# Restructured PE stage for the PEER query products and key scores, with unused semaphores and constants tidied

A Trainium2 kernel in raw Bass, reviewed for correctness before it was run.

## The reference

~~~python
import jax, jax.numpy as jnp
from jax import lax
import numpy as np
D_MODEL = 1024
BATCH = 1
SEQ = 512
DEPTH = 1
N_META = 16
BLOCK_Q = 128
EPS = 1e-6
ROPE_THETA = 10000.0
ATT_HEADS = 8
Q_LORA = 256
KV_LORA = 128
QK_NOPE = 64
QK_ROPE = 32
V_HEAD = 64
D_ATT = ATT_HEADS * V_HEAD
D_CONV = D_MODEL - D_ATT
CONV_WIDTH = 3
D_MIX = D_ATT + D_CONV
IN_COLS = Q_LORA + KV_LORA + QK_ROPE + 3 * D_CONV
PEER_HEADS = 8
N_KEYS = 128
N_EXPERTS = N_KEYS * N_KEYS
D_KEY = 256
PEER_TOPK = 16
PEER_BLOCK = 64
kernel_name = 'hymba_mla_shortconv_peer_layer'
def rms_norm(x, g):
    xf = x.astype(jnp.float32)
    y = xf * lax.rsqrt(jnp.mean(xf * xf, axis=-1, keepdims=True) + EPS)
    return (y * g.astype(jnp.float32)).astype(x.dtype)
def rope_tables(L):
    inv = 1.0 / (ROPE_THETA ** (jnp.arange(0, QK_ROPE, 2, dtype=jnp.float32) / QK_ROPE))
    ang = jnp.arange(L, dtype=jnp.float32)[:, None] * inv[None, :]
    return jnp.cos(ang), jnp.sin(ang)
def apply_rope(x, cos, sin):
    xf = x.astype(jnp.float32)
    x1, x2 = xf[..., :QK_ROPE // 2], xf[..., QK_ROPE // 2:]
    return jnp.concatenate([x1 * cos - x2 * sin, x1 * sin + x2 * cos], axis=-1).astype(x.dtype)
def mla_attention(c_q, c_kv, k_rope, q_norm_g, w_uq, kv_norm_g, w_ukv, cos, sin):
    B, L, _ = c_q.shape
    q = jnp.einsum('blr,rf->blf', rms_norm(c_q, q_norm_g), w_uq).reshape(B, L, ATT_HEADS, QK_NOPE + QK_ROPE)
    q_nope = q[..., :QK_NOPE]
    q_rope = apply_rope(q[..., QK_NOPE:], cos[None, :, None], sin[None, :, None])
    kv = jnp.einsum('blr,rf->blf', rms_norm(c_kv, kv_norm_g), w_ukv).reshape(B, L, ATT_HEADS, QK_NOPE + V_HEAD)
    k_nope, v = kv[..., :QK_NOPE], kv[..., QK_NOPE:]
    k_rope = apply_rope(k_rope, cos[None], sin[None])
    q = jnp.concatenate([q_nope, q_rope], axis=-1)
    k = jnp.concatenate([k_nope, jnp.broadcast_to(k_rope[:, :, None], (B, L, ATT_HEADS, QK_ROPE))], axis=-1)
    scale = (QK_NOPE + QK_ROPE) ** -0.5
    n_blk = L // BLOCK_Q
    q_blocks = q.reshape(B, n_blk, BLOCK_Q, ATT_HEADS, QK_NOPE + QK_ROPE).swapaxes(0, 1)
    k_pos = jnp.arange(L)
    neg = jnp.finfo(jnp.float32).min
    def one_block(args):
        qb, i = args
        s = jnp.einsum('bqhd,bkhd->bhqk', qb, k).astype(jnp.float32) * scale
        q_pos = i * BLOCK_Q + jnp.arange(BLOCK_Q)
        s = jnp.where(k_pos[None, :] <= q_pos[:, None], s, neg)
        p = jax.nn.softmax(s, axis=-1).astype(v.dtype)
        return jnp.einsum('bhqk,bkhd->bqhd', p, v)
    out = lax.map(one_block, (q_blocks, jnp.arange(n_blk)))
    return out.swapaxes(0, 1).reshape(B, L, D_ATT)
def short_conv(b_gate, c_gate, u, conv_w, conv_b):
    z = c_gate * u
    zp = jnp.pad(z, ((0, 0), (CONV_WIDTH - 1, 0), (0, 0)))
    L = z.shape[1]
    conv = conv_b + conv_w[0] * zp[:, 0:L] + conv_w[1] * zp[:, 1:L + 1] + conv_w[2] * zp[:, 2:L + 2]
    return b_gate * conv
def peer_ffn(x, w_query, keys1, keys2, u, v):
    B, L, _ = x.shape
    q = jnp.einsum('bld,df->blf', x, w_query).reshape(B, L, PEER_HEADS, 2, D_KEY // 2)
    s1 = jnp.einsum('blhd,nd->blhn', q[..., 0, :], keys1).astype(jnp.float32)
    s2 = jnp.einsum('blhd,nd->blhn', q[..., 1, :], keys2).astype(jnp.float32)
    v1, i1 = lax.top_k(s1, PEER_TOPK)
    v2, i2 = lax.top_k(s2, PEER_TOPK)
    cand = (v1[..., :, None] + v2[..., None, :]).reshape(B, L, PEER_HEADS, PEER_TOPK * PEER_TOPK)
    best, flat = lax.top_k(cand, PEER_TOPK)
    expert = (jnp.take_along_axis(i1, flat // PEER_TOPK, axis=-1) * N_KEYS
              + jnp.take_along_axis(i2, flat % PEER_TOPK, axis=-1))
    gate = jax.nn.softmax(best, axis=-1).astype(x.dtype)
    n_blk = L // PEER_BLOCK
    def blockify(a):
        return a.reshape(B, n_blk, PEER_BLOCK, *a.shape[2:]).swapaxes(0, 1)
    def one_block(args):
        xb, eb, gb = args
        ue = u[eb]
        ve = v[eb]
        act = jax.nn.gelu(jnp.einsum('bthkd,btd->bthk', ue, xb))
        return jnp.einsum('bthk,bthkd->btd', gb * act, ve)
    out = lax.map(one_block, (blockify(x), blockify(expert), blockify(gate)))
    return out.swapaxes(0, 1).reshape(B, L, D_MODEL)
def setup_inputs(seed: int = 0) -> dict:
    key = jax.random.key(seed)
    ks = jax.random.split(key, 24)
    f32 = jnp.float32
    def nrm(k, shape, scale):
        return jax.random.normal(k, shape, f32) * scale
    def gain(k, shape):
        return 1.0 + 0.02 * jax.random.normal(k, shape, f32)
    return {
        'x': nrm(ks[0], (BATCH, SEQ, D_MODEL), 1.0),
        'meta_tokens': nrm(ks[1], (N_META, D_MODEL), 1.0),
        'norm1_g': gain(ks[2], (DEPTH, D_MODEL)),
        'w_in': nrm(ks[3], (DEPTH, D_MODEL, IN_COLS), D_MODEL ** -0.5),
        'q_norm_g': gain(ks[4], (DEPTH, Q_LORA)),
        'w_uq': nrm(ks[5], (DEPTH, Q_LORA, ATT_HEADS * (QK_NOPE + QK_ROPE)), Q_LORA ** -0.5),
        'kv_norm_g': gain(ks[6], (DEPTH, KV_LORA)),
        'w_ukv': nrm(ks[7], (DEPTH, KV_LORA, ATT_HEADS * (QK_NOPE + V_HEAD)), KV_LORA ** -0.5),
        'conv_w': nrm(ks[8], (DEPTH, CONV_WIDTH, D_CONV), CONV_WIDTH ** -0.5),
        'conv_b': nrm(ks[9], (DEPTH, D_CONV), 0.01),
        'attn_out_g': gain(ks[10], (DEPTH, D_ATT)),
        'conv_out_g': gain(ks[11], (DEPTH, D_CONV)),
        'w_out': nrm(ks[12], (DEPTH, D_MIX, D_MODEL), D_MIX ** -0.5),
        'norm2_g': gain(ks[13], (DEPTH, D_MODEL)),
        'peer_w_query': nrm(ks[14], (DEPTH, D_MODEL, PEER_HEADS * D_KEY), D_MODEL ** -0.5),
        'peer_keys1': nrm(ks[15], (DEPTH, N_KEYS, D_KEY // 2), (D_KEY // 2) ** -0.5),
        'peer_keys2': nrm(ks[16], (DEPTH, N_KEYS, D_KEY // 2), (D_KEY // 2) ** -0.5),
        'peer_u': nrm(ks[17], (DEPTH, N_EXPERTS, D_MODEL), D_MODEL ** -0.5),
        'peer_v': nrm(ks[18], (DEPTH, N_EXPERTS, D_MODEL), PEER_HEADS ** -0.5),
        'final_g': gain(ks[19], (D_MODEL,)),
    }
def reference(x, meta_tokens, norm1_g, w_in, q_norm_g, w_uq, kv_norm_g, w_ukv, conv_w, conv_b,
              attn_out_g, conv_out_g, w_out, norm2_g, peer_w_query, peer_keys1, peer_keys2,
              peer_u, peer_v, final_g):
    B, S, _ = x.shape
    L = N_META + S
    L_pad = -(-L // BLOCK_Q) * BLOCK_Q
    meta = jnp.broadcast_to(meta_tokens[None].astype(x.dtype), (B, N_META, D_MODEL))
    h = jnp.concatenate([meta, x], axis=1)
    h = jnp.pad(h, ((0, 0), (0, L_pad - L), (0, 0)))
    cos, sin = rope_tables(L_pad)
    o1 = Q_LORA
    o2 = o1 + KV_LORA
    o3 = o2 + QK_ROPE
    o4 = o3 + D_CONV
    o5 = o4 + D_CONV
    for l in range(DEPTH):
        hn = rms_norm(h, norm1_g[l])
        p = jnp.einsum('bld,df->blf', hn, w_in[l])
        c_q, c_kv, k_rope = p[..., :o1], p[..., o1:o2], p[..., o2:o3]
        b_gate, c_gate, u = p[..., o3:o4], p[..., o4:o5], p[..., o5:]
        attn = mla_attention(c_q, c_kv, k_rope, q_norm_g[l], w_uq[l], kv_norm_g[l], w_ukv[l], cos, sin)
        conv = short_conv(b_gate, c_gate, u, conv_w[l], conv_b[l])
        mixed = jnp.concatenate([rms_norm(attn, attn_out_g[l]), rms_norm(conv, conv_out_g[l])], axis=-1)
        h = h + jnp.einsum('blf,fd->bld', mixed, w_out[l])
        h = h + peer_ffn(rms_norm(h, norm2_g[l]), peer_w_query[l], peer_keys1[l], peer_keys2[l],
                         peer_u[l], peer_v[l])
    return rms_norm(h, final_g)[:, N_META:L]
_drawn_inputs = setup_inputs
def setup_inputs(seed=0):
    import zlib
    import numpy as np
    out = dict(_drawn_inputs(seed))
    spreads = {}
    factors = {'q_norm_g': 3.458,
     'conv_b': 4.998,
     'attn_out_g': 9.913,
     'conv_out_g': 10.423,
     'norm2_g': 9.596,
     'final_g': 8.05}
    for name, (base, spread) in spreads.items():
        noise = np.random.default_rng([zlib.crc32(name.encode()), seed]).standard_normal(out[name].shape)
        drawn = base * np.exp(spread * noise) if base else spread * noise
        out[name] = __import__('jax').numpy.asarray(drawn.astype(out[name].dtype))
    for name, factor in factors.items():
        out[name] = (out[name] * factor).astype(out[name].dtype)
    return out
~~~

## The kernel before

This version passed the check below.

Parts that the change does not touch are left out, as marked.

~~~python
from contextlib import ExitStack
import concourse.bass as bass
import numpy as np
from concourse import mybir
D = 1024
T = 512
META = 16
L = T + META
KD = D // 128
EPS = 1e-6
HEADS, NOPE, ROPE, VDIM = 8, 64, 32, 64
QL, KVL = 256, 128
DC = 512
NK = 128
TOPK = 16
QT = T // 128
SCALE = float(NOPE + ROPE) ** -0.5
NEG = -3.0e38
N_IN = 17
N_OUT = 8
WRING = 4
PHEADS = 8
WIDE = 4
NCAND = WIDE * TOPK + (TOPK - WIDE) * 4
ADV = 10
EARLY = 6
SOLO = ADV - EARLY
CHUNKS = NK // 2
HALF = 64
GROUP = 8
SLOTS = 4
GROUPS = HALF // GROUP
WARM_UPS = 8
WARM_COLUMNS = 256
J_PARTS = (slice(0, 16), slice(16, NK))
GSCALE = 4096.0
G1, GQ, GKV, GA, GC, G2, GF, CW, CB, NVEC = 0, 8, 10, 11, 15, 19, 27, 35, 47, 51
def hymba_peer_kernel(nc, xT, metaT, vecs, consts, rope, w_tiles, w_uq, w_ukv, keysT, w_query, uT, v, yT):
    f32, f32r, f16, u32 = mybir.dt.float32, mybir.dt.float32r, mybir.dt.float16, mybir.dt.uint32
    ALU, ACT, AX = mybir.AluOpType, mybir.ActivationFunctionType, mybir.AxisListType
    gates_dram = nc.dram_tensor("gates_dram", (T // HALF, 128, NK, HALF), f32, kind="Internal").ap()
    gates_of = gates_dram.rearrange("q i j t -> i q j t")
    v_tiles = v.rearrange("(i j) d -> i j d", j=NK)
    ctx = ExitStack()
    with ctx:
        def sb(stack, name, shape, dt=f32):
            return stack.enter_context(nc.sbuf_tensor(name, shape, dt))
        const = sb(ctx, "const", [128, 3 * 128])
        ident, iota, ones = const[:, 0:128], const[:, 128:256], const[:, 256:384]
        vec = sb(ctx, "vec", [128, NVEC])
        eps = sb(ctx, "eps", [128, 1])
        early = ExitStack()
        qr_in = sb(early, "qr_in", [128, 4, T])
        wuq_t = sb(early, "wuq_t", [128, 8, 2, 128])
        early.close()
        acc = sb(ctx, "acc", [128, KD, T])
        front = ExitStack()
        normed = ExitStack()
        h_hi = sb(normed, "h_hi", [128, KD, L], f32r)
        h_lo = sb(normed, "h_lo", [128, KD, L], f32r)
        normed.close()
        m_hi = sb(front, "m_hi", [128, KD, T], f32r)
        m_lo = sb(front, "m_lo", [128, KD, T], f32r)
        spare = sb(front, "spare", [128, 2 * KD * META])
# ... lines 65 to 81 left out
        negmax = sb(front, "negmax", [128, HEADS * QT])
        xn_f = sb(front, "xn_f", [128, 2, T])
        r_in = sb(front, "r_in", [128, 2, L])
        proj = ExitStack()
# ... lines 86 to 138 left out
        pick = sb(gatep, "pick", [128, 4, T], f16)
        iotas = sb(gatep, "iotas", [128, NK, GROUP], f16)
        gatep.close()
        v_raw = sb(main, "v_raw", [128, 2, D])
# ... lines 143 to 153 left out
        bank = [ctx.enter_context(nc.psum_tensor(f"bank{p}", [128, 1024], f32)) for p in range(4)]
# ... lines 155 to 162 left out
        def sem(name):
            return ctx.enter_context(nc.semaphore(name))
        x_loaded = [sem(f"x_loaded{k}") for k in range(4)]
        meta_loaded, vec_loaded, const_loaded, causal_loaded, rope_loaded = (
            sem("meta_loaded"), sem("vec_loaded"), sem("const_loaded"), sem("causal_loaded"), sem("rope_loaded"))
        wuq_loaded, wukv_loaded, keys_loaded = sem("wuq_loaded"), sem("wukv_loaded"), sem("keys_loaded")
        w_loaded = [sem(f"w_loaded{s}") for s in range(WRING)]
        raw_loaded = [sem("raw_loaded0"), sem("raw_loaded1")]
        v_loaded = sem("v_loaded")
        gate_loaded = [sem("gate_loaded0"), sem("gate_loaded1")]
        stage_stored = [[sem(f"stage_stored_j{p}_{s}") for s in range(2)] for p in range(2)]
        y_stored = sem("y_stored")
        sq_ready, sq_summed, sum_ready, root_ready = sem("sq_ready"), sem("sq_summed"), sem("sum_ready"), sem("root_ready")
        sq_model_ready, sq_added = sem("sq_model_ready"), sem("sq_added")
        rstd_ready, norm_applied = sem("rstd_ready"), sem("norm_applied")
        eps_set, zeros_set = sem("eps_set"), sem("zeros_set")
        tile_done, in_taken, copied, conv_ready, resid_ready = (
            sem("tile_done"), sem("in_taken"), sem("copied"), sem("conv_ready"), sem("resid_ready"))
        h_hi_ready, h_lo_ready = sem("h_hi_ready"), sem("h_lo_ready")
        blk_ready, blk_hi, blk_lo = sem("blk_ready"), sem("blk_hi"), sem("blk_lo")
        wt_hi, wt_lo = sem("wt_hi"), sem("wt_lo")
        krope_ready, qrope_ready = sem("krope_ready"), sem("qrope_ready")
        scores_ready, bias_ready, probs_ready, probs_scaled = (
            sem("scores_ready"), sem("bias_ready"), sem("probs_ready"), sem("probs_scaled"))
        pt_ready, pt_copied, pv_ready, pv_copied = sem("pt_ready"), sem("pt_copied"), sem("pv_ready"), sem("pv_copied")
        xf_ready, xhi_ready, xlo_ready, xlo_pool_ready = (
            sem("xf_ready"), sem("xhi_ready"), sem("xlo_ready"), sem("xlo_pool_ready"))
        hi_ready, lo_ready, prod_done, prod_taken = sem("hi_ready"), sem("lo_ready"), sem("prod_done"), sem("prod_taken")
        first_loaded, first_hi, first_lo, first_done = (
            sem("first_loaded"), sem("first_hi"), sem("first_lo"), sem("first_done"))
        keyscore_done, keyscore_copied, keyscore_taken = sem("keyscore_done"), sem("keyscore_copied"), sem("keyscore_taken")
        hit_ready, hit_weighed = sem("hit_ready"), sem("hit_weighed")
        shifted, exps_ready, choice_ready = sem("shifted"), sem("exps_ready"), sem("choice_ready")
        pick_done, pick_copied = sem("pick_done"), sem("pick_copied")
        iotas_ready, pgate_ready, plo_ready = sem("iotas_ready"), sem("pgate_ready"), sem("plo_ready")
        onehot_hi_ready, onehot_lo_ready = sem("onehot_hi_ready"), sem("onehot_lo_ready")
        gmat_done, gmat_staged = sem("gmat_done"), sem("gmat_staged")
        w_ready, whi_ready, wlo_ready, vhi_ready, vlo_ready = (
            sem("w_ready"), sem("whi_ready"), sem("wlo_ready"), sem("vhi_ready"), sem("vlo_ready"))
        out_done, out_free = sem("out_done"), sem("out_free")
        y_ready = sem("y_ready")
        dve_step, act_step, pool_step = sem("dve_step"), sem("act_step"), sem("pool_step")
        passed = {e: sem(f"passed_{e}") for e in ("act", "dve")}
        def wait_apart(eng, name, s, value):
            eng.wait_ge(s, value)
            eng.sem_inc(passed[name], 1)
        def wait_taken(eng, n):
            if n < N_IN:
                eng.wait_ge(in_taken, n + 1)
            else:
                eng.wait_ge(copied, n - N_IN + 1)
        N_QKV = 17
        N_PROJ = N_IN + N_QKV
        NORM1, NORMQ, NORMKV, NORMC, NORMA, NORM2, NORMF = range(7)
        SQ_FROM = {NORMQ: 0, NORMKV: 2, NORMC: 3, NORMA: 7}
        SQ_COUNT = {NORMQ: 2, NORMKV: 1, NORMC: 4, NORMA: 4}
        MODEL_NORMS = (NORM1, NORM2, NORMF)
        def sq_model_slot(n, k):
            return (fin_sq[:, k % 2, :] if n == NORMF else sq_model[:, k % 2, 0:T] if n == NORM2 else sq_model[:, k % 2, :])
        def total_of(n):
            return fin_total[:, :] if n == NORMF else total[:, 0:T] if n == NORM2 else total[:, :]
        N_ATT = HEADS * QT
        MIX_STEPS = [9, 11, 13, 15]
        SOLO_FROM = PHEADS + EARLY
        FIRST_AT, SECOND_AT = 6, 3
        POOL_BLOCKS = (0, 2, 4)
        LOOKUP_AFTER = [3, 4, 5, 7, 8, 10, 12, 13]
        def buffer_of(n):
            return 0 if SOLO_FROM <= n < SOLO_FROM + SOLO else n % 2
        def before(n):
            if not isinstance(n, int):
                return n - 2
            return max(m for m in range(n) if buffer_of(m) == buffer_of(n))
        def loads_until(n, b):
            if isinstance(n, int):
                return 16 * sum(buffer_of(m) == b for m in range(n + 1))
            return 8 * (n - b) + 16 * (1 - SOLO // 2 if b else 1 + SOLO // 2)
# ... lines 240 to 258 left out
        def _(sp):
# ... lines 260 to 282 left out
            def load_u(c, b):
                sp.wait_ge(lo_ready, before(c + PHEADS) + 1)
                sp.dma_start(raw[b][:, :, :, :], uT[bass.ds(c, 1)].rearrange("c p t k e -> (c p) t k e")).then_inc(raw_loaded[b], 16)
            def load_v(c):
# ... lines 287 to 293 left out
            for h in range(PHEADS):
                if h >= 2:
                    sp.wait_ge(lo_ready, h - 1)
                load_query(h)
                if h == 0:
                    sp.wait_ge(norm_applied, NORM2 + 1)
                    sp.dma_start(keys[:, :, :], keysT).then_inc(keys_loaded, 16)
            for c in range(EARLY):
                load_u(c, buffer_of(c + PHEADS))
            for i in range(SOLO + 1):
                c = EARLY + i
                if i:
                    sp.wait_ge(first_lo, i)
                else:
                    sp.wait_ge(lo_ready, before(c + PHEADS) + 1)
                sp.dma_start(raw[0][:, 0], uT[c, :, 0]).then_inc(first_loaded, 16)
                sp.wait_ge(lo_ready, before(c + PHEADS) + 1)
                sp.dma_start(raw[0][:, 1], uT[c, :, 1]).then_inc(raw_loaded[0], 16)
            wait_stored(sp, 0, (0,))
# ... lines 313 to 319 left out
            wait_stored(sp, 1)
            with sp.Fori(1, (CHUNKS - ADV) // 2) as i:
                for b in range(2):
                    load_u(2 * i + b + ADV, b)
                    load_v(2 * i + b)
                    load_gate(2 * i + b, b)
            with sp.Fori((CHUNKS - ADV) // 2, CHUNKS // 2) as i:
                for b in range(2):
                    load_v(2 * i + b)
                    load_gate(2 * i + b, b)
            for k in range(KD):
                sp.wait_ge(y_ready, k + 1)
                sp.dma_start(yT[:, k, :], acc[:, k, :]).then_inc(y_stored, 16)
            sp.wait_ge(y_stored, 16 * KD)
        @block.tensor
        def _(pe):
            def sum_squares(n, pair, meta=False):
                for k in range(SQ_COUNT[n]):
                    q = SQ_FROM[n] + k
                    last_block = k == SQ_COUNT[n] - 1
                    pe.wait_ge(sq_ready, q + 1)
                    for cols, to in spans(meta):
                        last = nc.tensor.matmul(bank[pair][:, to], ones, sq[:, q % 2, cols], start=(k == 0), stop=last_block)
                    last.then_inc(sum_ready if last_block else sq_summed, 1)
            def sum_total(n, pair):
                pe.wait_ge(sq_added, (MODEL_NORMS.index(n) + 1) * (KD - 1))
                for cols, to in spans(n == NORM1):
                    last = nc.tensor.matmul(bank[pair][:, to], ones, total_of(n)[:, cols], start=True, stop=True)
                last.then_inc(sum_ready, 1)
            def stay_warm(count):
                for _ in range(count):
                    nc.tensor.matmul(bank[3][:, 0:WARM_COLUMNS], xn_f[:, 0, 0:128], xn_f[:, 0, 0:WARM_COLUMNS], start=True, stop=True)
            def parts_product(to, n, x_parts, part, order, waits=None):
                first = True
                for ws, xs in ((w_hi_t, x_parts[0]), (w_lo_t, x_parts[0]), (w_hi_t, x_parts[1])):
                    if n == 0 and ws is w_lo_t:
                        pe.wait_ge(wt_lo, 1)
                    for k in order:
                        if waits is not None:
                            pe.wait_ge(waits[1] if xs is x_parts[1] else waits[0], order.index(k) + 1)
                        last = nc.tensor.matmul(to, ws[:, n % 2, k, :], xs[:, k, part], start=first,
                                                stop=(ws is w_hi_t and xs is x_parts[1] and k == order[-1]))
                        first = False
                        if n == 0 and ws is w_hi_t and xs is x_parts[0]:
                            stay_warm(1)
                return last
            def in_product(n):
                pe.wait_ge(wt_lo if n else wt_hi, n + 1)
                if n >= 2:
                    wait_taken(pe, n - 2)
                of_meta = n >= 2 and (n < 5 or (n - 5) % 3 < 2)
                for cols, to in spans(True) if of_meta else [(slice(META, L), slice(0, T))]:
                    last = parts_product(bank[n % 2][:, to], n, (h_hi, h_lo), cols, range(KD), (h_hi_ready, h_lo_ready) if n == 0 else None)
                last.then_inc(tile_done, 1)
            pe.wait_ge(zeros_set, 1)
            stay_warm(WARM_UPS)
            in_product(0)
            pe.wait_ge(const_loaded, 16)
            sum_total(NORM1, 2)
            for n in range(1, 8):
                in_product(n)
            sum_squares(NORMQ, 3)
            pe.wait_ge(root_ready, NORM1 + 1)
            sum_squares(NORMKV, 2, meta=True)
            for n in range(8, N_IN):
                in_product(n)
            pe.wait_ge(wuq_loaded, 16)
            pe.wait_ge(wukv_loaded, 16)
            pe.wait_ge(norm_applied, NORMKV + 1)
            for m in range(N_QKV):
                n = N_IN + m
                wait_taken(pe, n - 2)
                to = bank[n % 2]
                if m < 8:
                    for k in range(2):
                        last = nc.tensor.matmul(to[:, 0:T], wuq_t[:, m, k, :], c_q[:, k, :], start=(k == 0), stop=(k == 1))
                elif m < 12:
                    w = wukv_t[:, (m - 8) * 128:(m - 7) * 128]
                    for cols, where in spans(True):
                        last = nc.tensor.matmul(to[:, where], w, c_kv[:, cols], start=True, stop=True)
                elif m < 16:
                    last = nc.tensor.matmul(to[:, 0:T], c_kv[:, META + (m - 12) * 128:META + (m - 11) * 128], wukv_t[:, DC:2 * DC],
                                            start=True, stop=True)
                else:
                    last = nc.tensor.matmul(to[0:META, 0:T], c_kv[:, 0:META], wukv_t[:, DC:2 * DC], start=True, stop=True)
                last.then_inc(tile_done, 1)
            sum_squares(NORMC, 2)
# ... lines 407 to 409 left out
            def scores(n):
                h, i = n // QT, n % QT
                if n >= QT:
                    pe.wait_ge(probs_ready, n - QT + 1)
                if i == QT - 1 and n > QT:
                    pe.wait_ge(pt_copied, n - QT + 1)
                if n == 3:
# ... lines 417 to 421 left out
                width = META + 128 * (i + 1)
                for cols, to in spans(True) if width == L else [(slice(0, width), slice(0, width))]:
                    nc.tensor.matmul(s[:, to], qa, kn[a:a + 64, h // 2, cols], start=True, stop=False)
                    last = nc.tensor.matmul(s[:, to], qb, kr[r:r + 32, cols], start=False, stop=True)
                last.then_inc(scores_ready, 1)
            def transpose_probs(n):
# ... lines 428 to 431 left out
                for j in range(i + 1):
                    nc.tensor.transpose(turn_bank(n)[:, 128 * j:128 * j + 128], probs[:, n % 4, META + 128 * j:META + 128 * j + 128], ident)
                nc.tensor.transpose(meta_block(n), probs[:, n % 4, 0:META], ident).then_inc(pt_ready, 1)
            def attend(h):
                pe.wait_ge(pt_copied, QT * (h + 1))
                if h >= 2 and h % 2 == 0:
                    pe.wait_ge(pv_copied, h // 2)
                to = value_bank[64 * (h % 2):64 * (h % 2) + 64, :]
                nc.tensor.matmul(to[:, 0:T], v_meta[:, VDIM * h:VDIM * h + VDIM], ptm[:, h % 2, :], start=True, stop=False)
                for j in range(QT):
                    last = nc.tensor.matmul(to[:, 128 * j:T], v_att[:, j, VDIM * h:VDIM * h + VDIM],
                                            ptr[:, h % 2, j, 128 * j:T], start=False, stop=(j == QT - 1))
                last.then_inc(pv_ready, 1)
            for n in range(3):
                scores(n)
            for n in range(N_ATT):
                if n + 3 < N_ATT:
                    scores(n + 3)
                transpose_probs(n)
                if n % QT == 1 and n > QT:
                    attend(n // QT - 1)
            attend(HEADS - 1)
            pe.wait_ge(pt_copied, N_ATT)
            sum_squares(NORMA, 3)
            for m in range(N_OUT):
                n = N_IN + m
                pe.wait_ge(wt_lo, n + 1)
                if m >= 2:
                    pe.wait_ge(resid_ready, m - 1)
                parts_product(bank[m % 2][:, 0:T], n, (m_hi, m_lo), slice(0, T), (4, 5, 6, 7, 0, 1, 2, 3),
                              (blk_hi, blk_lo) if m == 0 else None).then_inc(tile_done, 1)
            sum_total(NORM2, 2)
            def product(b, to, piece=range(6 * KD)):
                parts = ((s_hi, x_hi), (s_hi, x_lo), (s_lo, x_hi))
                for n in piece:
                    t, (ws, xs), k = n // (3 * KD), parts[n // KD % 3], n % KD
                    last = nc.tensor.matmul(to[:, 512 * t:512 * t + 512], ws[b][:, t, k, :], xs[:, k, :],
                                            start=(n % (3 * KD) == 0), stop=(n % (3 * KD) == 3 * KD - 1))
                if n == 6 * KD - 1:
                    last.then_inc(prod_done, 1)
                return last
            pe.wait_ge(resid_ready, N_OUT)
            def first_product():
                def part(ws, xs, k, start=False, stop=False):
                    for t in range(2):
                        last = nc.tensor.matmul(bank[0][:, 512 * t:512 * t + 512], ws[0][:, t, k, :], xs[:, k, :],
                                                start=start, stop=stop)
                    return last
                pe.wait_ge(hi_ready, 1)
                for k in range(KD):
                    pe.wait_ge(xhi_ready, k + 1)
                    part(s_hi, x_hi, k, start=(k == 0))
                pe.wait_ge(lo_ready, 1)
                for k in range(KD):
                    part(s_lo, x_hi, k)
                pe.wait_ge(xlo_ready, KD - len(POOL_BLOCKS))
                pe.wait_ge(xlo_pool_ready, len(POOL_BLOCKS))
                for k in range(KD):
                    last = part(s_hi, x_lo, k, stop=(k == KD - 1))
                last.then_inc(prod_done, 1)
            def two_heads(g):
                for b in range(2):
                    if isinstance(g, int) and b == 0:
                        first_product()
                        pe.wait_ge(keys_loaded, 16)
                        continue
                    pe.wait_ge(lo_ready, 2 * g + b + 1)
                    if not isinstance(g, int):
                        pe.wait_ge(prod_taken, 2 * g)
                    product(b, bank[b])
                for b in range(2):
                    pe.wait_ge(prod_taken, 2 * g + b + 1)
                    if not isinstance(g, int):
                        pe.wait_ge(keyscore_copied, 2 * g)
                    for t in range(QT):
                        for side in range(2):
                            last = nc.tensor.matmul(bank[2 + b][:, (2 * t + side) * NK:(2 * t + side + 1) * NK],
                                                    qk[:, b, side, 128 * t:128 * t + 128], keys[:, side, :],
                                                    start=True, stop=True)
                    last.then_inc(keyscore_done, 1)
            two_heads(0)
            with pe.Fori(1, PHEADS // 2) as g:
                two_heads(g)
            def u_product(c, b):
                pe.wait_ge(lo_ready, c + PHEADS + 1)
                pe.wait_ge(prod_taken, c + PHEADS - 1)
                product(b, bank[b])
            with pe.Fori(0, EARLY // 2) as i:
                for b in range(2):
                    u_product(2 * i + b, b)
            pe.wait_ge(choice_ready, 1)
            pe.wait_ge(keyscore_copied, PHEADS)
            for a in range(3):
                for t in range(QT):
                    src = expert[:, a, t] if a < 2 else best[:, t]
                    last = nc.tensor.transpose(pick_bank(a)[:, 128 * t:128 * t + 128], src.rearrange("p h s -> p (h s)"), ident)
                last.then_inc(pick_done, 1)
            pe.wait_ge(pick_copied, 4)
            def gate_matrices(i, solo=None):
                for g in range(GROUPS):
                    pe.wait_ge(onehot_hi_ready, GROUPS * i + g + 1)
                    if g % 4 < 3:
                        pe.wait_ge(onehot_lo_ready, 3 * GROUPS // 4 * i + g - g // 4 + 1)
                    if not isinstance(i, int) or i or g > 1:
                        pe.wait_ge(gmat_staged, GROUPS * i + g - 1)
                    for t in range(GROUP):
                        to = bank[2 + g % 2][:, t * NK:(t + 1) * NK]
                        row = onehot[:, g % SLOTS, 0, :, t]
                        nc.tensor.matmul(to, row, onehot[:, g % SLOTS, 2, :, t], start=True, stop=False)
                        last = nc.tensor.matmul(to, row, onehot[:, g % SLOTS, 1, :, t], start=False, stop=True)
                    last.then_inc(gmat_done, 1)
                    if solo is None:
                        continue
                    if g == 0:
                        pe.wait_ge(first_lo, i + 1)
                        pe.wait_ge(prod_taken, SOLO_FROM + i - 1)
                    if g == GROUPS // 2:
                        pe.wait_ge(lo_ready, SOLO_FROM + i + 1)
                    piece = 6 * KD // GROUPS
                    last = product(0, bank[solo], range(piece * g, piece * (g + 1)))
                    if g == GROUPS // 2 - 1:
                        last.then_inc(first_done, 1)
            for s in range(2):
                gate_matrices(s, s)
            with pe.Fori(1, SOLO // 2) as i:
                for s in range(2):
                    gate_matrices(2 * i + s, s)
            with pe.Fori(SOLO, T // HALF) as i:
                gate_matrices(i)
            def out_product(c, b):
                pe.wait_ge(vlo_ready, c + 1)
                pe.wait_ge(wlo_ready, c + 1)
                for m in range(KD):
# ... lines 565 to 567 left out
                    for t in range(2):
                        for vs, ws in ((v_hi, w_hi), (v_hi, w_lo), (v_lo, w_hi)):
                            last = nc.tensor.matmul(to, vs[:, b, t, 128 * m:128 * m + 128], ws[:, b, t, :],
                                                    start=(n == 0), stop=(n == 5))
                            n += 1
# ... lines 573 to 577 left out
            with pe.Fori((CHUNKS - ADV) // 2, CHUNKS // 2) as i:
                for b in range(2):
                    out_product(2 * i + b, b)
            pe.wait_ge(prod_taken, CHUNKS + PHEADS)
            sum_total(NORMF, 0)
        @block.scalar
        def _(sc):
# ... lines 585 to 612 left out
            def block_hi(k, to):
                sc.wait_ge(blk_ready, k + 1)
                nc.scalar.activation(to, xn_f[:, k % 2, 0:to.shape[-1]], ACT.Copy).then_inc(blk_hi, 1)
            tile_hi(0)
            sc.wait_ge(vec_loaded, 16)
            sc.wait_ge(meta_loaded, 16)
            for k in range(KD):
                sc.wait_ge(x_loaded[k // 2], 16)
                nc.scalar.activation(h_hi[:, k, :], hT[:, k, :], ACT.Copy, scale=vec[:, G1 + k:G1 + k + 1]).then_inc(h_hi_ready, 1)
                square_model(NORM1, k, hT[:, k, :])
            tile_hi(1)
# ... lines 624 to 708 left out
            for h in range(PHEADS):
                split_hi(h + 1 - PHEADS, (h + 1) % 2)
                sc.wait_ge(prod_done, h + 1)
                if h >= 2:
                    sc.wait_ge(keyscore_done, h - 1)
                nc.scalar.activation(qk[:, h % 2], bank[h % 2][:, :].rearrange("p (s t) -> p s t", s=2),
                                     ACT.Copy).then_inc(prod_taken, 1)
                sc.wait_ge(keyscore_done, h + 1)
                if h >= 4:
                    sc.wait_ge(keyscore_taken, h - 3)
                nc.scalar.activation(score[:, h % 4], bank[2 + h % 2][:, :].rearrange("p (t s n) -> p t s n", t=QT, s=2),
                                     ACT.Copy).then_inc(keyscore_copied, 1)
            def gelu(c, b, slot):
                wait_apart(sc, "act", prod_done, c + PHEADS + 1)
                nc.scalar.activation(act[:, slot].rearrange("p s t n -> p (s t n)"), bank[b][:, :],
                                     ACT.Gelu_apprx_tanh).then_inc(prod_taken, 1)
            def solo_hi(i, tile):
                if tile == 0:
# ... lines 727 to 731 left out
                if tile == 1 or (isinstance(i, int) and i == 0):
                    sc.wait_ge(prod_done, before(SOLO_FROM) + 1 if isinstance(i, int) and i == 0 else SOLO_FROM + i)
                nc.scalar.activation(s_hi[0][:, tile], raw[0][:, tile], ACT.Copy).then_inc(hi_ready if tile else first_hi, 1)
            for c in range(EARLY):
# ... lines 736 to 805 left out
            for c in range(CHUNKS - ADV + 1, CHUNKS):
                out_hi(c, c % 2, slice(c % ADV, c % ADV + 1))
            sc.wait_ge(prod_done, PHEADS + CHUNKS)
            for k in range(KD):
                sc.wait_ge(out_free, 4 + KD * (CHUNKS - 1) + k + 1)
# ... lines 811 to 813 left out
        def _(pool):
# ... lines 815 to 819 left out
            def block_lo(k, to, hi):
                pool.wait_ge(blk_hi, k + 1)
                nc.gpsimd.tensor_tensor(to, xn_f[:, k % 2, 0:to.shape[-1]], hi.bitcast(f32), ALU.subtract).then_inc(blk_lo, 1)
            tile_lo(0)
            tile_lo(1)
# ... lines 825 to 828 left out
            nc.gpsimd.tensor_tensor(kr[:, :], kr_in[:, 0, :], rope_t[:, 0, :], ALU.mult)
            nc.gpsimd.tensor_tensor(kr_in[:, 1, :], kr_in[:, 1, :], rope_t[:, 1, :], ALU.mult).then_inc(pool_step, 1)
            pool.wait_ge(pool_step, 1)
            nc.gpsimd.tensor_tensor(kr[:, :], kr[:, :], kr_in[:, 1, :], ALU.add).then_inc(krope_ready, 1)
            for n in range(7, N_IN + 2):
# ... lines 834 to 846 left out
            def split_lo(c, b):
                n = c + PHEADS
                pool.wait_ge(hi_ready, n + 1)
                nc.gpsimd.tensor_tensor(s_lo[b][:, :, :, :].rearrange("p t k e -> p (t k e)"),
                                        raw[b][:, :, :, :].rearrange("p t k e -> p (t k e)"),
                                        s_hi[b][:, :, :, :].rearrange("p t k e -> p (t k e)").bitcast(f32),
                                        ALU.subtract).then_inc(lo_ready, 1)
            def solo_lo(i, tile):
                if tile == 0:
# ... lines 856 to 858 left out
                nc.gpsimd.tensor_tensor(s_lo[0][:, tile].rearrange("p k e -> p (k e)"), raw[0][:, tile].rearrange("p k e -> p (k e)"),
                                        s_hi[0][:, tile].rearrange("p k e -> p (k e)").bitcast(f32),
                                        ALU.subtract).then_inc(lo_ready if tile else first_lo, 1)
            for n in range(SOLO_FROM + 1):
                if n < SOLO_FROM:
# ... lines 864 to 871 left out
                if n in LOOKUP_AFTER:
                    lookup(LOOKUP_AFTER.index(n))
            pool.wait_ge(plo_ready, 1)
            def low_columns(i, second=True, first=True):
                for g in range(GROUPS):
                    if g == SECOND_AT and second:
                        solo_lo(i, 1)
                    if g % 4 < 3:
                        pool.wait_ge(onehot_hi_ready, GROUPS * i + g + 1)
                        lo = pick[:, 3, bass.ds(HALF * i + GROUP * g, GROUP)]
                        nc.gpsimd.tensor_tensor(onehot[:, g % SLOTS, 1], onehot[:, g % SLOTS, 1],
                                                lo.unsqueeze(1).broadcast_to([128, NK, GROUP]), ALU.mult).then_inc(onehot_lo_ready, 1)
                    if g == FIRST_AT and first:
                        solo_lo(i + 1, 0)
# ... lines 886 to 891 left out
            def weigh(c, b, slot):
                pool.wait_ge(gate_loaded[b], 16 * (c // 2) + 16 if isinstance(c, int) else 8 * (c - b) + 16)
                pool.wait_ge(prod_taken, c + PHEADS + 1)
                w = act[:, slot].rearrange("p s t (q n) -> p (s t) q n", n=HALF)
                nc.gpsimd.tensor_tensor(w, w, gate[:, b].rearrange("p q t n -> p t q n"), ALU.mult).then_inc(w_ready, 1)
# ... lines 897 to 907 left out
        def _(dve):
            steps = [0]
            def chain(ins):
                steps[0] += 1
                ins.then_inc(dve_step, 1)
                dve.wait_ge(dve_step, steps[0])
            def invert(n, width):
                dve.wait_ge(root_ready, n + 1)
# ... lines 916 to 926 left out
            def apply(to, src, gain, r):
                return nc.vector.scalar_tensor_tensor(to, src, vec[:, gain:gain + 1], r, ALU.mult, ALU.mult)
            nc.vector.memset(xn_f[:, 0, :], 0.0).then_inc(zeros_set, 1)
            nc.vector.memset(eps[:, :], EPS).then_inc(eps_set, 1)
            dve.wait_ge(vec_loaded, 16)
            for k in range(KD):
                dve.wait_ge(h_hi_ready, k + 1)
                nc.vector.scalar_tensor_tensor(h_lo[:, k, :], hT[:, k, :], vec[:, G1 + k:G1 + k + 1], h_hi[:, k, :].bitcast(f32),
                                               ALU.mult, ALU.subtract).then_inc(h_lo_ready, 1)
                if k:
                    add_square(NORM1, k)
# ... lines 938 to 1001 left out
            def normalise(n):
# ... lines 1003 to 1005 left out
                nc.vector.tensor_scalar(probs[:, n % 4, 0:width], probs[:, n % 4, 0:width], rowsum[:, 1, n:n + 1],
                                        None, ALU.mult).then_inc(probs_scaled, 1)
            def take_pair(p):
                dve.wait_ge(pv_ready, 2 * p + 2)
                nc.vector.tensor_copy(att[:, p, :], value_bank).then_inc(pv_copied, 1)
            def mix(n, src, gain, b, k):
                if k == 0:
                    invert(n, T)
                if b >= 2:
                    dve.wait_ge(blk_lo, b - 1)
                apply(xn_f[:, b % 2, 0:T], src[:, k, :], gain + k, rstd[:, n % 2, 0:T]).then_inc(blk_ready, 1)
                if k == 3:
                    dve.wait_ge(blk_ready, b + 1)
# ... lines 1019 to 1072 left out
            PER_HEAD = 12
            with dve.Fori(0, PHEADS // 4) as g:
                for q in range(4):
                    h = 4 * g + q
                    done = [0]
                    def link(ins):
                        done[0] += 1
                        ins.then_inc(dve_step, 1)
                        wait_apart(dve, "dve", dve_step, first + PER_HEAD * h + done[0])
                    wait_apart(dve, "dve", keyscore_copied, h + 1)
                    both = [(t, s) for t in range(QT) for s in range(2)]
                    last = top16([score[:, q, t, s, :] for t, s in both], [topv[:, s, t, :] for t, s in both],
# ... lines 1085 to 1131 left out
            def onehots_of(i):
                for g in range(GROUPS):
# ... lines 1134 to 1137 left out
                    hot = onehot[:, g % SLOTS]
                    nc.vector.tensor_tensor(hot[:, 1], iotas[:, :, :], spread(1), ALU.is_equal).then_inc(dve_step, 1)
                    nc.vector.tensor_tensor(hot[:, 0], iotas[:, :, :], spread(0), ALU.is_equal)
                    wait_apart(dve, "dve", dve_step, first_hot + GROUPS * i + g + 1)
                    if isinstance(i, int) and g == 0:
                        dve.wait_ge(pick_copied, 4)
                        nc.vector.tensor_tensor(pick[:, 3, :], pgate[:, :], pick[:, 2, :], ALU.subtract).then_inc(plo_ready, 1)
                    last = nc.vector.tensor_tensor(hot[:, 2], hot[:, 1], spread(2), ALU.mult)
                    if g % 4 == 3:
# ... lines 1147 to 1182 left out
def _rope_tables():
# ... lines 1184 to 1189 left out
    return np.tile(np.stack([cos, sin], 1), (128 // ROPE, 1, 1)).astype(np.float32)
def _lay_out(x, meta_tokens, norm1_g, w_in, q_norm_g, w_uq, kv_norm_g, w_ukv, conv_w, conv_b, attn_out_g, conv_out_g,
# ... lines 1192 to 1212 left out
    consts = np.concatenate([np.eye(128), np.tile(np.arange(128.0), (128, 1)), np.ones((128, 128)),
                             np.tile(zeros, (1, L - 128)), tri], 1)
# ... lines 1215 to 1230 left out
def kernel(**inputs):
# ... lines 1232 to 1235 left out
    args = {n: nc.dram_tensor(n, a.shape, mybir.dt.from_np(a.dtype), kind="ExternalInput").ap() for n, a in arrays.items()}
    yT = nc.dram_tensor("yT", (128, KD, T), mybir.dt.float32, kind="ExternalOutput").ap()
# ... lines 1238 to 1242 left out
~~~

## The change

The change takes the special case for the first pair of heads out of `two_heads` and gives the key-score matmuls their own helper, `key_scores(g, b)`. The first pair is written straight-line: head 0's product, head 0's key scores, head 1's product, head 1's key scores. The top-k work on head 0 can therefore begin while the PE is still on head 1's product. The remaining pairs keep their loop, and semaphores that nothing uses any more are removed.

~~~diff
--- before.py
+++ after.py
@@ -29,10 +29,9 @@
 HALF = 64
 GROUP = 8
 SLOTS = 4
 GROUPS = HALF // GROUP
-WARM_UPS = 8
-WARM_COLUMNS = 256
+WARM_UPS, WARM_COLUMNS = 8, 256
 J_PARTS = (slice(0, 16), slice(16, NK))
 GSCALE = 4096.0
 G1, GQ, GKV, GA, GC, G2, GF, CW, CB, NVEC = 0, 8, 10, 11, 15, 19, 27, 35, 47, 51
 def hymba_peer_kernel(nc, xT, metaT, vecs, consts, rope, w_tiles, w_uq, w_ukv, keysT, w_query, uT, v, yT):
@@ -193,16 +192,16 @@
         keyscore_done, keyscore_copied, keyscore_taken = sem("keyscore_done"), sem("keyscore_copied"), sem("keyscore_taken")
         hit_ready, hit_weighed = sem("hit_ready"), sem("hit_weighed")
         shifted, exps_ready, choice_ready = sem("shifted"), sem("exps_ready"), sem("choice_ready")
         pick_done, pick_copied = sem("pick_done"), sem("pick_copied")
-        iotas_ready, pgate_ready, plo_ready = sem("iotas_ready"), sem("pgate_ready"), sem("plo_ready")
+        plo_ready = sem("plo_ready")
         onehot_hi_ready, onehot_lo_ready = sem("onehot_hi_ready"), sem("onehot_lo_ready")
         gmat_done, gmat_staged = sem("gmat_done"), sem("gmat_staged")
         w_ready, whi_ready, wlo_ready, vhi_ready, vlo_ready = (
             sem("w_ready"), sem("whi_ready"), sem("wlo_ready"), sem("vhi_ready"), sem("vlo_ready"))
         out_done, out_free = sem("out_done"), sem("out_free")
         y_ready = sem("y_ready")
-        dve_step, act_step, pool_step = sem("dve_step"), sem("act_step"), sem("pool_step")
+        dve_step, pool_step = sem("dve_step"), sem("pool_step")
         passed = {e: sem(f"passed_{e}") for e in ("act", "dve")}
         def wait_apart(eng, name, s, value):
             eng.wait_ge(s, value)
             eng.sem_inc(passed[name], 1)
@@ -347,9 +346,10 @@
                     last = nc.tensor.matmul(bank[pair][:, to], ones, total_of(n)[:, cols], start=True, stop=True)
                 last.then_inc(sum_ready, 1)
             def stay_warm(count):
                 for _ in range(count):
-                    nc.tensor.matmul(bank[3][:, 0:WARM_COLUMNS], xn_f[:, 0, 0:128], xn_f[:, 0, 0:WARM_COLUMNS], start=True, stop=True)
+                    nc.tensor.matmul(bank[3][:, 0:WARM_COLUMNS], xn_f[:, 0, 0:128], xn_f[:, 0, 0:WARM_COLUMNS],
+                                     start=True, stop=True)
             def parts_product(to, n, x_parts, part, order, waits=None):
                 first = True
                 for ws, xs in ((w_hi_t, x_parts[0]), (w_lo_t, x_parts[0]), (w_hi_t, x_parts[1])):
                     if n == 0 and ws is w_lo_t:
@@ -368,9 +368,10 @@
                 if n >= 2:
                     wait_taken(pe, n - 2)
                 of_meta = n >= 2 and (n < 5 or (n - 5) % 3 < 2)
                 for cols, to in spans(True) if of_meta else [(slice(META, L), slice(0, T))]:
-                    last = parts_product(bank[n % 2][:, to], n, (h_hi, h_lo), cols, range(KD), (h_hi_ready, h_lo_ready) if n == 0 else None)
+                    last = parts_product(bank[n % 2][:, to], n, (h_hi, h_lo), cols, range(KD),
+                                         (h_hi_ready, h_lo_ready) if n == 0 else None)
                 last.then_inc(tile_done, 1)
             pe.wait_ge(zeros_set, 1)
             stay_warm(WARM_UPS)
             in_product(0)
@@ -488,31 +489,31 @@
                 pe.wait_ge(xlo_pool_ready, len(POOL_BLOCKS))
                 for k in range(KD):
                     last = part(s_hi, x_lo, k, stop=(k == KD - 1))
                 last.then_inc(prod_done, 1)
-            def two_heads(g):
+            def key_scores(g, b):
+                pe.wait_ge(prod_taken, 2 * g + b + 1)
+                if not isinstance(g, int):
+                    pe.wait_ge(keyscore_copied, 2 * g)
+                for t in range(QT):
+                    for side in range(2):
+                        last = nc.tensor.matmul(bank[2 + b][:, (2 * t + side) * NK:(2 * t + side + 1) * NK],
+                                                qk[:, b, side, 128 * t:128 * t + 128], keys[:, side, :],
+                                                start=True, stop=True)
+                last.then_inc(keyscore_done, 1)
+            first_product()
+            pe.wait_ge(keys_loaded, 16)
+            key_scores(0, 0)
+            pe.wait_ge(lo_ready, 2)
+            product(1, bank[1])
+            key_scores(0, 1)
+            with pe.Fori(1, PHEADS // 2) as g:
                 for b in range(2):
-                    if isinstance(g, int) and b == 0:
-                        first_product()
-                        pe.wait_ge(keys_loaded, 16)
-                        continue
                     pe.wait_ge(lo_ready, 2 * g + b + 1)
-                    if not isinstance(g, int):
-                        pe.wait_ge(prod_taken, 2 * g)
+                    pe.wait_ge(prod_taken, 2 * g)
                     product(b, bank[b])
                 for b in range(2):
-                    pe.wait_ge(prod_taken, 2 * g + b + 1)
-                    if not isinstance(g, int):
-                        pe.wait_ge(keyscore_copied, 2 * g)
-                    for t in range(QT):
-                        for side in range(2):
-                            last = nc.tensor.matmul(bank[2 + b][:, (2 * t + side) * NK:(2 * t + side + 1) * NK],
-                                                    qk[:, b, side, 128 * t:128 * t + 128], keys[:, side, :],
-                                                    start=True, stop=True)
-                    last.then_inc(keyscore_done, 1)
-            two_heads(0)
-            with pe.Fori(1, PHEADS // 2) as g:
-                two_heads(g)
+                    key_scores(g, b)
             def u_product(c, b):
                 pe.wait_ge(lo_ready, c + PHEADS + 1)
                 pe.wait_ge(prod_taken, c + PHEADS - 1)
                 product(b, bank[b])
~~~

## The check

The check is the build for the chip, then a run in the instruction-level simulator with its race detector on. The run must end, and the outputs must be finite and agree with the reference within bounds. The ways it can end:

A. it passes
B. a data race: two accesses to the same memory (SBUF, PSUM or DRAM) that nothing orders, a PSUM bank conflict among them
C. a semaphore race: a wait that different increments can meet, or an increment or clear that is not ordered with a wait and can change what the wait sees
D. deadlock or hang: instructions wait on each other for ever, whether the build finds the cycle, the simulator stops, or the run times out
E. NaN or inf turns up in an output or on the way
F. wrong values: finite, but they differ from the reference by more than the check allows
G. a read of memory that was never written or still holds another tile's data, or an access out of bounds
H. the build refuses the kernel: no space, an operand or instruction that the hardware rules do not allow, or a check of the builder such as low-precision accumulation
I. the chip stops the program with an error

## The review, before the run

**What really moves.** The Fori body over g = 1..3 emits the same sequence as before. For each b it waits `lo_ready` 2g+b+1 and `prod_taken` 2g, then runs `product(b, bank[b])`. The two score blocks follow, with waits `prod_taken` 2g+b+1 and `keyscore_copied` 2g. Only the first pair differs: the scores of head 0 now precede `product(1, bank[1])`.

**Deadlock.** `key_scores(0, 0)` waits `prod_taken` >= 1.
- ACT gives that increment in iteration h = 0, after `split_hi(-7, 1)` and `prod_done` >= 1. `first_product` raises `prod_done`.
- The split of query tile 1 needs only its load. SP issues loads 0 and 1 without waiting on `lo_ready`; the wait on `norm_applied` between them does not depend on the moved PE work.
- ACT then waits `keyscore_done` >= 1, which the PE now gives sooner.
- `product(1)` needs `lo_ready` >= 2, which Pool gives after ACT's earlier split of tile 1. There is no cycle.

**Counts.** After the first pair, `prod_done` = 2 and `keyscore_done` = 2, as before. The loop adds 6 to each, for 8 heads. Later waits such as `keyscore_copied, PHEADS` and `prod_taken, c + PHEADS - 1` are unaffected. Each of these semaphores still has one incrementing engine in program order, so no wait gains an ambiguous increment.

**PSUM `bank[2]`.** Its previous use here is `sum_total(NORM2, 2)`, read for the root. That read leads through `root_ready`, the DVE's inversion and apply, and the x split to `xhi_ready`. `first_product` waits `xhi_ready` up to KD, so the early score write is ordered without help from `product(1)`. ACT then copies `bank[2]` while the PE fills `bank[1]`; each `bank[p]` is 1024 fp32, two whole hardware banks, so they are disjoint. `bank[1]` is still covered by `resid_ready, N_OUT`.

**`qk` and `keys`.** `qk[:, 0]` is written before `prod_taken` 1. Its rewrite at h = 2 waits `keyscore_done` >= 1, which is exactly the moved block. `pe.wait_ge(keys_loaded, 16)` still precedes every read of `keys`.

**Earlier ACT progress.** ACT can now reach `split_hi` of tile 2 while `product(1)` runs. It writes `s_hi[0]`. The PE's reads of that buffer ended at `prod_done` 1, on which ACT has already waited in h = 0. Pool's read of it ended at `lo_ready` 1, which the PE waited on before `prod_done` 1. Pool's write of `s_lo[0]` follows `hi_ready` 3, so it is ordered too. `raw[0]` is reloaded only after `lo_ready` 1.

**Earlier `score` write and top-k.** SBUF regions are overlaid through closed stacks, so an earlier first write could meet an old reader. By `keyscore_done` 1 the PE has passed the output projection, the norm total, `xlo_ready` and `xlo_pool_ready`. Still open can be Pool's half of tile 1's split, `product(1)` and the loads of query tiles 2 and 3. They use `raw[0]`, `raw[1]`, `s_hi[1]`, `s_lo[1]`, `x_hi` and `x_lo`, which later heads need alongside `score` anyway.

**Numerics.** The operands and the accumulation order inside each group are the same. No group is open across the reordered block: `first_product` closes with `stop` at its last k, and each score matmul starts and stops its own 128 columns.

**Removed names.** `iotas_ready`, `pgate_ready` and `act_step` appear in no visible use. The DVE one-hot code waits `pick_copied, 4` and increments `plo_ready`. A use in an omitted line would be a NameError at build time. This deserves the least trust because it rests on lines not shown. The `WARM_UPS` and line-wrap edits do nothing.

**Python scope.** `last` is local to `key_scores`, and `product` and `first_product` are defined before they are called.

Chances: A 93%, B 2%, C 0.5%, D 1%, E 0.3%, F 0.7%, G 0.5%, H 1.8%, I 0.2%.

Forecast: A

## The result

The version passed the check.

## Which parts matter

Each of these was run through the same check:

- the change without its part at lines 197 to 197 (from `iotas_ready, pgate_ready, plo_ready = sem("iotas_ready"), sem("pgate_r`) of the kernel before: passed the check
- the change without its part at lines 204 to 204 (from `dve_step, act_step, pool_step = sem("dve_step"), sem("act_step"), sem(`) of the kernel before: passed the check
- the change without its part at lines 492 to 514 (from `def two_heads(g):`) of the kernel before: passed the check

## Why

**What the change alters for the first pair.** Before, the PE ran head 0's product, head 1's product, head 0's scores and head 1's scores. Now head 0's scores come before `product(1, bank[1])`. The only PE wait that no longer stands in front of `key_scores(0, 0)` is `pe.wait_ge(lo_ready, 2)`, which concerns head 1's tiles. The waits that cover head 0's operands are still there.

**`qk` and `keys`.** ACT writes `qk[:, 0]` and raises `prod_taken` to 1. `key_scores` begins with `pe.wait_ge(prod_taken, 2 * g + b + 1)`, which is 1 at `g = 0, b = 0`. `pe.wait_ge(keys_loaded, 16)` stands before the call.

**No cycle.** In code order the PE has `first_product()`, which raises `prod_done` to 1, and then the wait on `prod_taken`. ACT at `h = 0` has `split_hi(h + 1 - PHEADS, (h + 1) % 2)`, then `sc.wait_ge(prod_done, h + 1)`, then the copy that raises `prod_taken`, then `sc.wait_ge(keyscore_done, h + 1)`. Each wait is met by an earlier step of the other engine. Tile 1's split precedes both ACT waits, so `lo_ready` 2 does not hang on the moved scores. A call of `key_scores(0, 0)` above `first_product()` would have locked: the PE would wait for `prod_taken` 1, which needs a `prod_done` that the PE raises only later (not run).

**Counts.** The straight-line pair raises `prod_done` and `keyscore_done` to 2. The loop runs `g` = 1, 2, 3 and adds 6 to each, giving 8 for eight heads.

**PSUM.** In the loop `key_scores` also executes `pe.wait_ge(keyscore_copied, 2 * g)`. At `g = 1` that is 2, so ACT has copied `bank[2]` and `bank[3]` before either is written again. `g` is no Python int there, so the guard `if not isinstance(g, int):` lets the wait through. Without it the order would rest on `prod_taken` 3, which ACT raises at `h = 2`, after it has issued both score copies (not run). The new overlap, ACT reading `bank[2]` while the PE fills `bank[1]`, uses separate tensors of 4 KiB per partition.

**ACT running ahead.** After the earlier `keyscore_done` 1, ACT can split tile 2 into `s_hi[0]` while `product(1, bank[1])` runs. That product reads `s_hi[1]` and `s_lo[1]`. The PE's reads of `s_hi[0]` and `s_lo[0]` ended at `prod_done` 1, on which ACT had waited. SP reloads `raw[0]` only after `sp.wait_ge(lo_ready, h - 1)`, which is 1 for `h = 2`.

**Removed semaphores.** The build passed without `iotas_ready`, `pgate_ready` and `act_step`, so no line that the build executes still names them.

**What the runs settle.** The full change passed, and so did the three versions that each leave out one part: the semaphores at line 197, `act_step` at line 204, or the restructuring at lines 492 to 514. Both orders of the first pair are therefore accepted. The evidence does not show whether the new order is faster. Nor does it show how the earlier first write of `score` is kept apart from older tenants of the same SBUF bytes; the race detector reported nothing, but the layout is in omitted lines. The `WARM_UPS` rewrite and the wrapped lines change no instruction and were not run alone.

## On a chip

The Trainium skill's page "PSUM — Partial Sum Buffer" says that two engines on one bank and quadrant at once raise an error on the chip; by the code, the new overlap of an ACT read of `bank[2]` with PE writes to `bank[1]` uses different banks. Nothing shown gives a chip run, so whether the earlier key scores save time, and how the engines' real timing plays out in the overlap, stays open.

## The review in hindsight

The forecast of A was right. The deciding step was to separate what moved from what was merely rewritten: "Only the first pair differs: the scores of head 0 now precede `product(1, bank[1])`." From there the review followed the consequence onto the other engine, with "ACT can now reach `split_hi` of tile 2 while `product(1)` runs", and closed it through `prod_done` 1, `lo_ready` 1 and the double buffers.

It could have been shorter. The move takes exactly one wait, `pe.wait_ge(lo_ready, 2)`, from in front of the first score block, and naming that would have bounded the check of that block's operands at once.

The place it trusted least, the removed semaphore names, was settled by the build. The version with line 197 restored and the one with line 204 restored passed as well. Its argument about `score` sharing SBUF with older buffers was by inference, as the layout is omitted; the passing run agrees with it without proving the reason given.

## What to carry to other kernels

When a block of one engine's work is moved earlier, list the waits that used to stand before it and no longer do, and check that none of them covered its operands. Then follow the semaphore that the block raises, since its waiter can now run ahead: check each buffer that it, and the engines that wait on it in turn, read or write against the work that was jumped over. When a semaphore is deleted as unused, look for its name in the whole file.
